# A change to a kernel

A Trainium2 kernel in raw Bass for eight cores. Each change is traced through the code before it is run; then its result is given, and at the end why.

## The inputs

From the reference program:

~~~python
D_MODEL = 1024
BATCH = 8
SEQ = 8192
DEPTH = 1
DEC_BATCH = 16
DEC_SEQ = 32
PAST_LEN = 2048
CHUNK = 64
SGU_CHUNK = 128
N_SGU_HEADS = 4
SGU_WIDTH = D_MODEL // 2
SGU_HEAD_DIM = SGU_WIDTH // N_SGU_HEADS
N_CONV_GROUPS = 4
CONV_WIDTH = D_MODEL // 2
CONV_K = 3
MIX_WIDTH = SGU_WIDTH + CONV_WIDTH
IN_PROJ = 2 * SGU_WIDTH + 3 * CONV_WIDTH
N_MEM = 256
N_MEM_HEADS = 4
MEM_HEAD_DIM = D_MODEL // N_MEM_HEADS
D_FF = -(-8 * D_MODEL // (3 * 256)) * 256
ALPHA = (2.0 * DEPTH) ** 0.25
BETA = (8.0 * DEPTH) ** -0.25
LN_EPS = 1e-5
kernel_name = 'hybrid_sgu_shortconv_memxattn_step'
def setup_inputs(seed: int = 0) -> dict:
    key = jax.random.key(seed)
    ks = iter(jax.random.split(key, 40))
    nrm = lambda shape, scale: jax.random.normal(next(ks), shape, jnp.float32) * scale
    gain = lambda shape: 1.0 + nrm(shape, 0.01)
    L = DEPTH
    return {
        'x_prompt': nrm((BATCH, SEQ, D_MODEL), 1.0),
        'x_sample': nrm((DEC_BATCH, DEC_SEQ, D_MODEL), 1.0),
        'cache_mem_k': nrm((L, DEC_BATCH, N_MEM, N_MEM_HEADS, MEM_HEAD_DIM), 1.0),
        'cache_mem_v': nrm((L, DEC_BATCH, N_MEM, N_MEM_HEADS, MEM_HEAD_DIM), BETA),
        'state_conv': nrm((L, DEC_BATCH, CONV_K - 1, CONV_WIDTH), 1.0),
        'mem_prompt': nrm((BATCH, N_MEM, D_MODEL), 1.0),
        'w_in': nrm((L, D_MODEL, IN_PROJ), D_MODEL ** -0.5),
        'sgu_ln_g': gain((L, N_SGU_HEADS, SGU_HEAD_DIM)),
        'sgu_ln_b': nrm((L, N_SGU_HEADS, SGU_HEAD_DIM), 0.01),
        'w_s': nrm((L, N_SGU_HEADS, SGU_CHUNK, SGU_CHUNK), SGU_CHUNK ** -0.5),
        'b_s': gain((L, N_SGU_HEADS, SGU_CHUNK)),
        'w_conv': nrm((L, CONV_K, CONV_WIDTH), CONV_K ** -0.5),
        'w_out': nrm((L, MIX_WIDTH, D_MODEL), BETA * MIX_WIDTH ** -0.5),
        'ln_mix_g': gain((L, D_MODEL)),
        'ln_mix_b': nrm((L, D_MODEL), 0.01),
        'w_q': nrm((L, D_MODEL, D_MODEL), D_MODEL ** -0.5),
        'w_mem_k': nrm((L, D_MODEL, D_MODEL), D_MODEL ** -0.5),
        'w_mem_v': nrm((L, D_MODEL, D_MODEL), BETA * D_MODEL ** -0.5),
        'w_mem_o': nrm((L, D_MODEL, D_MODEL), BETA * D_MODEL ** -0.5),
        'ln_mem_g': gain((L, D_MODEL)),
        'ln_mem_b': nrm((L, D_MODEL), 0.01),
        'w_gate': nrm((L, D_MODEL, D_FF), D_MODEL ** -0.5),
        'w_up': nrm((L, D_MODEL, D_FF), D_MODEL ** -0.5),
        'w_down': nrm((L, D_FF, D_MODEL), BETA * D_FF ** -0.5),
        'ln_ffn_g': gain((L, D_MODEL)),
        'ln_ffn_b': nrm((L, D_MODEL), 0.01),
    }
~~~

## The kernel

This version passes the check below. Parts that the changes do not touch are left out, as marked.

~~~python
import contextlib
import numpy as np
import concourse.bass as bass
import concourse.mybir as mybir
from concourse.bass_utils import run_bass_kernel_spmd
F32 = mybir.dt.float32
BF16 = mybir.dt.bfloat16
FP16 = mybir.dt.float16
AF = mybir.ActivationFunctionType
ALU = mybir.AluOpType
AX = mybir.AxisListType
D = 1024
DFF = 2816
ALPHA = 2.0 ** 0.25
EPS = 1e-5
ROOT = 0.5 ** 0.5
NCORES = 8
SEVEN = (1, 2, 6, 7, 5, 3, 4)
PLACE = {i: k for k, i in enumerate(SEVEN)}
# ... lines 20 to 27 stand in the diff
    def __init__(self):
        self.now = None
        self.source = {}
        self.awaits = {}
    def enter(self, engine, stg):
        self.now = (engine, stg)
    def signalled(self, event):
        if self.now is not None:
            self.source[event] = self.now
            self.awaits.setdefault(self.now, set())
    def awaited(self, event):
        if self.now is not None:
            self.awaits.setdefault(self.now, set()).add(event)
class Sig:
# ... lines 42 to 49 left out
    def up(self, *key):
        assert key not in self.count, key
        self.n += self.step
        self.count[key] = self.n
        self.journal.signalled((self.name, key))
        return self.sem, self.step
    def at(self, *key):
        self.journal.awaited((self.name, key))
        return self.sem, (1 if self.known is None else self.known[key])
# ... lines 59 to 99 left out
def weave(first, second):
    def spent(x):
        return x[1] if x[0] is None else cost(x[0])
    out = []
    ta = sum(spent(x) for x in first) or 1.0
    tb = sum(spent(x) for x in second) or 1.0
    a = b = 0.0
    i = j = 0
    while i < len(first) or j < len(second):
        if j >= len(second) or (i < len(first) and a / ta <= b / tb):
            out.append(first[i])
            a += spent(first[i])
            i += 1
        else:
            out.append(second[j])
            b += spent(second[j])
            j += 1
    return [x for x in out if x[0] is not None]
# ... lines 118 to 121 left out
LATE = {"vector": {"C": 0.9}, "scalar": {"C": 1.9, "sc": 0.8}}
# ... lines 123 to 135 left out
def stages_out(u):
    out = []
    for s in range(4):
        out += [(("o", u, 0, s), 0.0), (("st", u, "ln1", s, 0), DELAY["st"])]
    for s in range(4):
        out.append((("o", u, 1, s), 0.0))
        out += norm_steps(u, "ln1", s)
    for s in range(4):
        out += [lag(LAGS["x1t"][s]), (("x1t", u, s), 0.0)]
    return out
def stages_att(u):
    out = []
    late = []
    for n in range(2):
        for s in range(4):
            out += [(("sc", u, n, s), 0.0), (("sn", u, n, s), DELAY["sn"])]
            late.append((n, s))
            if len(late) > 2:
                out.append((("pt", u) + late[-3], 0.0))
    return out
def stages_val(u):
    out = [(("g", u, 0, 0), 0.0), (("st", u, "ln2", 0, 0), DELAY["st"]), (("pt", u, 1, 2), 0.0), (("g", u, 0, 1), 0.0),
           (("st", u, "ln2", 1, 0), DELAY["st"]), (("pt", u, 1, 3), 0.0)]
    for s in (2, 3):
        out += [(("g", u, 0, s), 0.0), (("st", u, "ln2", s, 0), DELAY["st"])]
    for s in range(4):
        out.append((("g", u, 1, s), 0.0))
        out += norm_steps(u, "ln2", s)
    return out
def stages_next(u, v):
    out = []
    for s in range(4):
        if v is not None:
            out += [(("v", v, s), 0.0), (("vn", v, s), DELAY["vn"])]
    if v is not None:
        out += stages_mix(v, (0,))
    return out + [(("x2t", u, s), 0.0) for s in range(4)]
def share(stages, part):
    total = sum(cost(x[0]) for x in stages)
    at, n = 0.0, 0
# ... lines 176 to 201 left out
def stages_dn(t):
    out = []
    for i in SEVEN:
        for g in range(3):
            out.append((("dn", t, i, g), 0.0))
# ... lines 207 to 211 left out
LANES = {
    "tensor": {"F": ("gu", "dn", "ga", "up", "pg", "pd"), "E": ("x1t", "x2t")},
    "vector": {"F": ("gu", "qm", "hs", "s2", "s4", "T", "up", "pg", "fm", "fd", "dn", "pd"), "N": ("st", "lm", "la", "lb"), "S": ("sc", "sn"),
               "V": ("v", "vn")},
    "scalar": {"E": ("x1t", "x2t"), "C": ("xin", "C"), "V": ("vn",), "X": ("x16",), "S": ("sc",), "P": ("pt",), "G": ("gu",),
               "Q": ("qs", "ga", "pg")},
    "gpsimd": {"V": ("v",), "L": ("lm",), "H": ("hs",), "Q": ("qs",), "W": ("gl", "dl")},
    "sync": {"F": ("gu", "dn", "fd", "fm", "fl"), "Y": ("ys", "xr")},
}
# ... lines 221 to 231 stand in the diff
          ("vector", "s4"): -1.9, ("vector", "sn"): -2.1, ("scalar", "C"): 4.6, ("scalar", "xin"): -1.0, ("scalar", "vn"): -5.0,
          ("scalar", "x1t"): -1.4}
# ... lines 234 to 240 stand in the diff
        return cost(stg)
    if engine == "vector" and stg[0] == "dn":
        return {1: 1.38, 2: 2.75, 6: 1.38, 5: 4.1, 3: 2.75, 4: 2.75}.get(stg[2], 0.0) if stg[3] == 2 else 0.05
    if engine == "vector" and stg[0] == "gu":
        return 0.69 if stg[3] in (2, 5, 4) else 0.02
# ... lines 246 to 250 left out
    for engine, stg in journal.awaits:
# ... lines 252 to 268 left out
    at = {e: {lane: 0 for lane in by} for e, by in lanes.items()}
# ... lines 270 to 307 left out
        t, _, lane, stg = best[e]
# ... lines 309 to 322 left out
def program(NT, known, orders):
# ... lines 324 to 326 left out
    S = "S"
    def din(name, shape, dt=F32):
        return nc.dram_tensor(name, shape, dt, kind="ExternalInput").ap()
    def dout(name, shape, dt=F32):
        return nc.dram_tensor(name, shape, dt, kind="ExternalOutput").ap()
# ... lines 332 to 362 left out
    with contextlib.ExitStack() as st:
# ... lines 364 to 381 left out
        snap = T("snap", [128, 4, 2, 2, 256], F32)
        lng = [T("lng%d" % i, [128, D], F32) for i in range(2)]
        lnb = [T("lnb%d" % i, [128, D], F32) for i in range(2)]
        late = T("late", [128, 2 * D], F32)
# ... lines 386 to 462 left out
        GROUPS = ((0, 1, 2), (3, 4, 5), (6, 7, 8), (9, 10))
        FORMS = [(k, c) for g in GROUPS for k in "gd" for c in g]
        def summed(k, c, i, n):
            o = (FORMS.index((k, c)) % 2) * 4096 + FSLOT[i] * 1024
            return form[:, o:o + n]
        def written(k, c, i):
            return d_form[FSLOT[i]][FORMS.index((k, c)) % 2]
        def rewritten(k, c, i):
            k2, c2 = FORMS[FORMS.index((k, c)) - 2]
            return written(k2, c2, i).at(k2, c2, FSLOT[i])
        DSLOT = (6, 2, 3)
        def dslot(c):
            return fslot(DSLOT[c % 3])
# ... lines 476 to 478 left out
        def sig(name, step=1):
            sigs[name] = Sig(st.enter_context(nc.semaphore(name)), None if known is None else known[name], step, name, journal)
            return sigs[name]
        mps, fps = sig("mps"), sig("fps")
        s_xT, s_x2T, s_PT, s_vb, s_xin, s_acc, s_exp, s_x16 = [sig("a_" + n) for n in ("xT", "x2T", "PT", "vb", "xin", "acc", "exp", "x16")]
        s_snap, s_silu, s_copy = sig("a_snap"), sig("a_silu"), sig("a_copy")
        s_vst, s_vnm, s_cx, s_conv, s_tb, s_mix = [sig("v_" + n) for n in ("vst", "vnm", "cx", "conv", "tb", "mix")]
# ... lines 486 to 492 stand in the diff
        d_mo = [sig("d_mo%d" % i, 16) for i in range(RM)]
        d_fo = [sig("d_fo%d" % i, 16) for i in range(3)]
        d_fd = [sig("d_fd%d" % i, 16) for i in range(3)]
        d_x = [sig("d_x%d" % i, 16) for i in range(10)]
        d_y = [sig("d_y%d" % i, 16) for i in range(9)]
        d_xt = [sig("d_xt%d" % i, 16) for i in range(2)]
        d_xt1 = [sig("d_xt1_%d" % i, 16) for i in range(2)]
        d_xts = sig("d_xts", 16)
        d_ck = [sig("d_ck%d" % i, 16) for i in range(2)]
        d_mem = sig("d_mem", 16)
        d_c = [sig("d_c%d" % i, 16) for i in range(6)]
        d_ln = [sig("d_ln%d" % i, 16) for i in range(3)]
        d_kvo = [sig("d_kvo%d" % i, 16) for i in range(2)]
        d_wmo, d_vs = sig("d_wmo", 16), sig("d_vs", 16)
        d_form = [[sig("d_form%d_%d" % (i, p), 16) for p in range(2)] for i in range(4)]
        d_pg = [sig("d_pg%d" % i, 16) for i in range(3)]
        d_plain = [sig("d_plain%d" % i, 16) for i in range(3)]
        d_out = sig("d_out", 16)
        BM = Banks(banks[4:8], None if known is None else known["BM"],
                   {"xt": s_xT, "v": s_vb, "xin": s_xin, "C": s_cx, "sg": s_tb, "u": s_mix, "B": s_mix, "o": s_res, "x1t": s_xT,
                    "sc": s_exp, "pt": s_PT, "g": s_res, "x2t": s_x2T, "cst": s_dc, "mt": s_copy, "kv": s_dc, "kt": s_copy,
# ... lines 514 to 577 left out
        def fdone(t, k):
            if k < 39:
                return fps.at(t, "gu", *GUSEQ[min(2 * k + 1, 76)])
            i, g = divmod(k - 39, 3)
            return fps.at(t, "dn", SEVEN[i], g)
        ORDER = [(("const",), 0.0)]
        for u, n in ((0, 4), (S, 1), (1, 4)):
            for s in range(n):
                ORDER += [(("v", u, s), 0.0), (("vn", u, s), 3.2)]
            if u == 0:
                ORDER.append((("cst",), 0.0))
        for m in range(4):
            for u, v in ((0, None), (S, 0), (1, S), (None, 1)):
                if u is not None:
# ... lines 592 to 599 stand in the diff
                    ORDER += [(("o", u, n, s), 0.0)] + (norm_steps(u, "ln1", s, False) if n else [(("st", u, "ln1", s, 0), 1.3)])
                if n and u == 0:
                    ORDER += [(("x16", S, "ln1", 0), 0.0), (("x1t", S, 0), 0.0), (("x16", 0, "ln1", 0), 0.5)]
        turns = [(0, 0), (0, 1), (0, 2), (0, 3), (1, 0), (1, 1), (1, 2), (1, 3)]
        def turning(kind, li, i):
            x = [((kind,) + turns[i], 0.0)]
            return x + ([(("x16", turns[i + 2][0], li, turns[i + 2][1]), 0.5)] if i + 2 < len(turns) else [])
        ORDER.append((("x16", 0, "ln1", 1), 0.5))
# ... lines 608 to 615 stand in the diff
            for kh in range(2):
                ORDER += [(("fa", 0, n, kh, r), 0.0) for r in range(4)]
            ORDER += [(("pt", S, n, i), 0.0) for i in range(2)]
        pair = [(u, n, s) for n in range(2) for u in (0, 1) for s in range(4)]
        for i, x in enumerate(pair):
# ... lines 621 to 656 left out
        for g in range(4):
            late = [(("fl", 0), 0.5)]
            for c in GROUPS[g]:
                if c == 0:
                    first += gated(0, 0)
                    x = [y for i in range(4, 8) for y in [lag(0.5)] + turning("x2t", "ln2", i)]
                    first += weave(gated(0, 1), x)
# ... lines 664 to 666 left out
                if g == 3:
                    late += rest + [(("fl", c - 8), 0.5)]
                    first.append((("fm", c), 1.0))
                else:
                    first += rest + [(("fm", c), 1.0)] + ([(("gl", GNEXT[c]), 1.0)] if c in GNEXT else [])
            first += downs(0, g, 4)
            rest = downs(S, g, 1) + downs(1, g, 4)
            if g == 3:
                late += rest + [(("fl", 3), 0.5)]
                first += [(("fd", c), 0.0) for c in GROUPS[g]]
            else:
                first += rest + [(("fd", c), 0.0) for c in GROUPS[g]] + [(("dl", c), 0.5) for c in GROUPS[g + 1]]
        first += last_norm(0, 4) + [(("xr", 2, s), 8.0 + s) for s in range(4)]
        n = share(first, EARLY_PART)
# ... lines 681 to 688 stand in the diff
            line = [(("T", t), DELAY["T"])] + stages_gu(t, more) + stages_dn(t)
            if more:
                n = share(line, MAIN_PART)
                ORDER += weave(line[:n], stages_mix(u, (1, 2, 3)) + stages_out(u) + stages_att(u) + stages_val(u))
                ORDER += weave(line[n:], stages_next(u, u + 1 if u + 1 < NT else None))
            else:
                ORDER += line
        for v, n in ((LAST, 4), (S, 1)):
            if v == LAST or NT == 1:
                for s in range(n):
                    ORDER += [(("lm", v, "ln3", s), 2.5), (("la", v, "ln3", s), 3.0), (("lb", v, "ln3", s), 4.0), (("ys", v, s), 6.0)]
# ... lines 700 to 703 left out
        for stg, delay in ORDER:
# ... lines 705 to 707 left out
        def before(stg, later, gap=0.02):
# ... lines 709 to 711 left out
        for i, stg in enumerate(COPIED[2:]):
            w = ("x16", stg[1], "ln1" if stg[0] == "x1t" else "ln2", stg[2])
            when[w] = max(when[w], when[COPIED[i]] + 0.3)
        for stg, _ in reversed(ORDER):
# ... lines 716 to 724 left out
        for stg, _ in ORDER:
# ... lines 726 to 734 left out
        for i, stg in enumerate(TAKERS[:-4]):
# ... lines 736 to 738 left out
        def due(engine):
            late = LATE.get(engine, {})
            return {stg: t + i * 1e-6 + (0.0 if len(stg) > 1 and stg[1] in (0, S, 1) else late.get(stg[0], 0.0)) for i, (t, stg) in enumerate(LINE)}
        DUE = {e: due(e) for e in ("tensor", "vector", "scalar", "gpsimd", "sync")}
        for i, (stg, _) in enumerate(ORDER):
# ... lines 744 to 800 left out
        def tensor_program(e):
# ... lines 802 to 829 left out
            for stg in walk("tensor"):
# ... lines 831 to 836 left out
                if kind == "cst":
                    e.wait_ge(*d_c[4].at("gb"))
                    e.wait_ge(*d_c[3].at("bs"))
                    e.wait_ge(*s_pc.at("ones"))
# ... lines 841 to 846 left out
                    e.matmul(b[:, :], lhsT=one_sb[0:1, :], rhs=bs_sb[0:1, :], start=False, stop=True,
                             skip_group_check=True).then_inc(*mps.up(0, "cst", 3))
# ... lines 849 to 854 left out
                    e.matmul(b[:, 0:256], lhsT=one_sb[0:1, :], rhs=bss_sb[0:1, :], start=False, stop=True,
                             skip_group_check=True).then_inc(*mps.up(0, "cst", 4))
# ... lines 857 to 897 left out
                elif kind == "o":
# ... lines 899 to 902 left out
                    e.wait_ge(*s_mix.at(u, "B", 3))
# ... lines 904 to 910 left out
                elif kind == "x1t":
                    if u in (0, S):
                        e.wait_ge(*s_dc.at("identb"))
                    e.wait_ge(*s_x16.at(u, "ln1", stg[2]))
# ... lines 915 to 934 left out
                elif kind == "q":
                    dh, rh = stg[2:]
                    if dh == 0 and rh == 0:
                        e.wait_ge(*s_xT.at(S, "x1t", 0))
# ... lines 939 to 946 left out
                    if rh == 1:
                        x.then_inc(*fps.up(S, "q", dh))
                elif kind == "wq":
                    dh, rh, dp = stg[2:]
# ... lines 951 to 962 left out
                elif kind == "fa":
                    n, kh, r = stg[2:]
                    if n == 0 and kh == 0 and r == 0:
                        e.wait_ge(*s_copy.at(0, "wq", 1, 1, 1))
                        e.wait_ge(*s_dc.at(0, "kv", 0, 1, 1))
# ... lines 968 to 974 left out
                elif kind == "fg":
                    n, kh, r = stg[2:]
                    if n == 0 and kh == 0 and r == 0:
                        e.wait_ge(*s_dc.at(0, "kv", 1, 1, 1))
# ... lines 979 to 999 left out
                elif kind == "sc":
# ... lines 1001 to 1003 left out
                    e.wait_ge(*s_xT.at(u, "x1t", s))
# ... lines 1005 to 1051 left out
                elif kind in ("ga", "up"):
                    c, F = stg[2:]
                    mat = int(kind == "up")
                    if kind == "ga" and F == 0:
                        if u == 0:
                            e.wait_ge(*d_fo[GHOME[c]].at("gu", c))
# ... lines 1058 to 1076 left out
                elif kind == "pd":
                    g, n, s = stg[2:]
                    if n == 0 and s == 0:
                        if u == 0:
                            for c in GROUPS[g]:
                                e.wait_ge(*d_fd[c % 3].at("dn", c))
# ... lines 1083 to 1095 left out
                elif kind == "gu":
# ... lines 1097 to 1102 left out
                    if i == 1:
                        if c >= 2:
                            e.wait_ge(*s_snap.at(t, c - 2, 3))
                        elif t == 2:
                            e.wait_ge(*s_res.at(S, "pd", 3, 1, 0))
                            e.wait_ge(*s_res.at(1, "pd", 3, 1, 3))
                        else:
                            e.wait_ge(*s_res.at(t - 1, "dn", 3, c))
                        if c == 0:
                            e.wait_ge(*s_x2T.at(t, "x2t", 1))
                    elif i == 2:
                        if c >= 2:
                            e.wait_ge(*s_add.at(t, c - 2, 4))
                        elif t > 2:
                            e.wait_ge(*s_res.at(t - 1, "dn", 4, c))
# ... lines 1118 to 1135 left out
                    r.then_inc(*fps.up(t, "gu", c, i))
                elif kind == "dn":
# ... lines 1138 to 1146 left out
                    elif i == 7 and g == 0:
                        e.wait_ge(*s_s3.at(t, 5))
# ... lines 1149 to 1152 left out
                    for j in range(2):
                        b = banks[j] if i in (1, 6, 5, 3) else banks[2 + j]
                        if g == 0:
# ... lines 1156 to 1159 left out
                            elif i == 6:
                                e.wait_ge(*s_res.at(t, "dn", 1, j))
                            elif i == 7:
                                e.wait_ge(*s_res.at(t, "dn", 2, j))
                            elif i == 5:
                                e.wait_ge(*s_res.at(t, "dn", 6, j))
                            elif i == 3:
                                e.wait_ge(*s_res.at(t, "dn", 5, j))
                            else:
                                e.wait_ge(*s_res.at(t, "dn", 7, j))
# ... lines 1170 to 1177 left out
                        if j == 1 or g == 2:
                            r.then_inc(*(fps.up(t, "dnj", i, 0) if j == 0 else fps.up(t, "dn", i, g)))
                elif kind == "tail":
                    for w, (h, nr, v) in enumerate(((halo_s, 4, S), (halo_p, 2, u))):
                        e.wait_ge(*s_hout.at(v, 3))
# ... lines 1183 to 1187 left out
        def vector_program(e):
            def tt(out, a, b, op, s, *key):
                e.tensor_tensor(out=out, in0=a, in1=b, op=op).then_inc(*s.up(*key))
# ... lines 1191 to 1199 left out
            for stg in walk("vector"):
# ... lines 1201 to 1206 left out
                if kind == "const":
                    e.wait_ge(*s_pc.at("identf"))
                    e.tensor_copy(out=identb[:], in_=identf[:]).then_inc(*s_dc.up("identb"))
                    e.tensor_copy(out=identh[:], in_=identf[:]).then_inc(*s_dc.up("identh"))
                    e.wait_ge(*s_pc.at("bmask"))
# ... lines 1212 to 1220 left out
                elif kind == "cst":
                    e.wait_ge(*mps.at(0, "cst", 3))
                    e.tensor_copy(out=Bsb[:].rearrange("p h i -> p (h i)"), in_=BM.of(0, "cst", 3)[:]).then_inc(*s_dc.up(0, "cst", 3))
                    e.wait_ge(*mps.at(0, "cst", 4))
                    e.tensor_copy(out=Bss[:].rearrange("p h i -> p (h i)"), in_=BM.of(0, "cst", 4)[:, 0:256]).then_inc(*s_dc.up(0, "cst", 4))
# ... lines 1226 to 1239 left out
                elif kind == "vn":
# ... lines 1241 to 1243 left out
                    e.wait_ge(*s_pw.at(u, "v", s_))
                    e.scalar_tensor_tensor(out=rsv[q][0:SP, 2, :], in0=mvv[q][0:SP, :, 0], scalar=-1.0, in1=rsv[q][0:SP, 1, :],
                                           op0=ALU.mult, op1=ALU.mult).then_inc(*s_vnm.up(u, s_))
                elif kind == "C":
# ... lines 1248 to 1254 left out
                    if past(u, m, 2):
                        e.wait_ge(*s_conv.at(*past(u, m, 2), 1))
                        e.wait_ge(*s_hout.at(*past(u, m, 2)))
# ... lines 1258 to 1296 left out
                elif kind in ("o", "g"):
# ... lines 1298 to 1301 left out
                    else:
                        e.wait_ge(*s_x16.at(u, "ln1", s))
                    e.wait_ge(*ps.at(*key))
                    addres(pool.of(*key), u, s, n, SP, True, key)
                elif kind == "st":
                    li, s, n = stg[2:]
                    if li == "ln3":
                        e.wait_ge(*s_res.at(u, "pd", 3, n, s))
                    else:
                        e.wait_ge(*s_res.at(u, "o" if li == "ln1" else "g", n, s))
# ... lines 1312 to 1328 left out
                elif kind == "lb":
# ... lines 1330 to 1333 left out
                    e.wait_ge(*s_pw.at(u, li, s))
# ... lines 1335 to 1348 left out
                elif kind == "sn":
                    k2 = stg[2:]
                    q = psoft(u, *k2)
                    e.wait_ge(*s_exp.at(u, "sc", *k2))
                    e.reciprocal(out=smx[q][0:SP, 4:6], in_=smx[q][0:SP, 2:4]).then_inc(*s_rin.up(u, *k2))
                    e.wait_ge(*s_rin.at(u, *k2))
                    if u == S:
                        tt(smx[q][0:SP, 4:6], smx[q][0:SP, 4:6], bmask[:, k2[0], :], ALU.mult, s_rin, u, "mask", *k2)
                        e.wait_ge(*s_rin.at(u, "mask", *k2))
# ... lines 1358 to 1360 left out
                    x.then_inc(*s_P.up(u, *k2))
                elif kind == "up":
# ... lines 1363 to 1365 left out
                    if c and c % 3 == 0 and F == 0:
                        e.wait_ge(*fps.at(u, "pd", c // 3 - 1, 1, 3))
                    tt(hT[:, hslot(u, c, F), :], BF.of(*key)[:], sgx[F], ALU.mult, s_hq, *key)
                elif kind == "pg":
                    c = stg[2]
                    e.wait_ge(*s_silu.at(*key))
                    tt(hT_s.rearrange("p (f c) t -> p f c t", f=2)[:, :, c, :], BF.of(*key)[:, 128:256].rearrange("p (f t) -> p f t", f=2),
                       sg_s[:, 0:128].rearrange("p (f t) -> p f t", f=2), ALU.mult, s_hq, *key)
                elif kind == "fm":
                    c = stg[1]
                    g = gslot(c)
                    b11, b12, b21, b22 = [g[:, j].rearrange("p k a n -> p (k a n)") for j in range(4)]
# ... lines 1378 to 1383 stand in the diff
                        elif c == 1 and i == 5:
                            e.wait_ge(*d_kvo[0].at(1, 1, 0))
                            e.wait_ge(*d_kvo[1].at(1, 1, 1))
                            e.wait_ge(*fps.at(S, "sc", 1, 1))
                        if i == 5:
                            tt(summed("g", c, 5, 1024), b12, b22, ALU.add, s_sum, "g", c, 5)
                        elif i == 6:
                            e.wait_ge(*s_sum.at("g", c, 5))
                            tt(summed("g", c, 6, 1024), summed("g", c, 5, 1024), b11, ALU.subtract, s_sum, "g", c, 6)
                        elif i == 7:
                            tt(summed("g", c, 7, 1024), b11, b12, ALU.subtract, s_sum, "g", c, 7)
# ... lines 1395 to 1419 stand in the diff
                    if g:
                        e.wait_ge(*s_res.at(u, "pd", g - 1, n, s))
                    else:
                        e.wait_ge(*s_x16.at(u, "ln2", s))
                    addres(BF.of(*key), u, s, n, SP, g == 0, key)
                elif kind == "T":
                    t = u
                    b11, b12, b21, b22 = x2T[:, 0:4, 0:256], x2T[:, 0:4, 256:512], x2T[:, 4:8, 0:256], x2T[:, 4:8, 256:512]
                    e.wait_ge(*s_x2T.at(t, "x2t", 3))
                    if t == 2:
                        e.wait_ge(*fps.at(S, "pd", 3, 1, 0))
                    tt(Tb[:, 0], b12, b11, ALU.subtract, s_T, t, 1)
                    e.wait_ge(*s_T.at(t, 1))
                    tt(Tb[:, 1], b22, Tb[:, 0], ALU.subtract, s_T, t, 2)
                    tt(b12, b22, b12, ALU.subtract, s_T, t, 3)
                    e.wait_ge(*s_T.at(t, 2))
                    tt(Tb[:, 2], b21, Tb[:, 1], ALU.subtract, s_T, t, 4)
                elif kind == "gu":
                    t, c, i = stg[1:]
                    if i in (2, 5, 4):
# ... lines 1440 to 1442 left out
                        e.wait_ge(*fps.at(t, "gu", c, i))
                        e.wait_ge(*s_snap.at(t, c, j))
                        tt(x, b[:].rearrange("p (a t) -> p a t", a=2), x, ALU.add, s_add, t, c, i)
                elif kind == "qm":
# ... lines 1447 to 1450 left out
                    e.wait_ge(*s_gu.at(t, p, q))
# ... lines 1452 to 1461 left out
                elif kind == "dn":
                    t, i, g = stg[1:]
                    if g == 2:
                        for j in range(2):
                            e.wait_ge(*fps.at(t, "dnj" if j == 0 else "dn", i, 0 if j == 0 else 2))
# ... lines 1467 to 1469 left out
                            elif i == 2:
                                e.wait_ge(*s_res.at(t, "dn", 1, j))
# ... lines 1472 to 1479 left out
                            elif i == 4:
                                e.wait_ge(*s_res.at(t, "dn", 6, j))
                                addres(banks[2 + j], t, 2 + j, 0, 128, False, (t, "dn", 4, j))
                        for j in range(2):
                            if i == 5:
                                e.wait_ge(*s_res.at(t, "dn", 5, j))
                                addres(banks[2 + j], t, 2 + j, 1, 128, False, (t, "dn", 7, j))
                        for j in range(2):
                            if i in (2, 5, 3, 4):
                                e.wait_ge(*s_res.at(t, "dn", 7 if i == 5 else i, j))
                                stats("ln3", t, j if i in (2, 3) else 2 + j, 1 if i in (5, 3) else 0, 128)
                elif kind == "s2":
                    t, k = stg[1:]
                    f0 = slice(4 * k, min(4 * k + 4, 11))
                    if k == 0:
                        e.wait_ge(*fps.at(t, "dn", 1, 2))
                        e.wait_ge(*s_hs.at(t, "X", 5))
                        e.wait_ge(*s_s3.at(t, 5))
                    tt(hT[:, f0, 0:256], Xb[:, f0, :], hT[:, f0, 0:256], ALU.subtract, s_hs, t, "S2", k)
                elif kind == "s4":
# ... lines 1500 to 1502 left out
                    if k == 0:
                        e.wait_ge(*fps.at(t, "dn", 2, 2))
# ... lines 1505 to 1510 left out
        def scalar_program(e):
# ... lines 1512 to 1515 left out
            for stg in walk("scalar"):
# ... lines 1517 to 1526 left out
                elif kind == "x2t":
# ... lines 1528 to 1533 left out
                    elif u not in (0, S) and s == 0:
                        e.wait_ge(*fps.at(u - 1, "gu", 10, 4))
# ... lines 1536 to 1545 left out
                elif kind == "vn":
# ... lines 1547 to 1553 left out
                    for d in homes:
                        for h in range(4):
                            hs = slice(h * 128, (h + 1) * 128)
# ... lines 1557 to 1561 left out
                elif kind == "xin":
                    m = stg[2]
                    e.wait_ge(*ps.at(*key))
                    if past(u, m):
                        e.wait_ge(*s_cx.at(past(u, m)[0], "C", past(u, m)[1]))
                    copy(xin[:, 0:Tn], pool.of(*key)[:, 0:Tn], s_xin, *key)
                elif kind == "C":
# ... lines 1569 to 1574 left out
                    e.wait_ge(*s_hin.at(u, m))
                    if past(u, m):
                        e.wait_ge(*s_mix.at(past(u, m)[0], "B", past(u, m)[1]))
# ... lines 1578 to 1584 left out
                elif kind == "q":
                    dh, rh = stg[2:]
                    if rh == 1:
                        e.wait_ge(*fps.at(S, "q", dh))
                        copy(o16_s[:, dh * 512:(dh + 1) * 512], BF.of(S, "q", dh)[0:64, :], s_copy, S, "q", dh, scale=1.0 / 16.0)
                elif kind == "wq":
                    dh, rh, dp = stg[2:]
# ... lines 1592 to 1645 left out
                elif kind == "gu":
                    t, c, i = stg[1:]
                    if i in (1, 6, 5, 3):
                        q = {1: 0, 6: 2, 5: 3, 3: 1}[i]
                        e.wait_ge(*fps.at(t, "gu", c, i))
# ... lines 1651 to 1671 left out
        def gpsimd_program(e):
# ... lines 1673 to 1687 left out
            def gload(c):
# ... lines 1689 to 1695 left out
                else:
# ... lines 1697 to 1699 left out
                    e.wait_ge(*s_sum.at("g", b, 3))
                    e.wait_ge(*d_pg[GHOME[b]].at("g", b, 4))
                e.dma_start(out=gblock(c), in_=w_gu[c]).then_inc(*d_fo[GHOME[c]].up("gu", c))
            def dload(c):
                if c == 0:
                    e.wait_ge(*fps.at(S, "pv", 1))
                elif c < 3:
                    e.wait_ge(*mps.at(0, "fg", 1, 1, 3))
                    e.wait_ge(*fps.at(S, "g", 1, 0))
# ... lines 1709 to 1717 stand in the diff
                if u is not None and kind not in ("fm", "fd", "gl", "dl", "fl"):
                    SP, ns, Tn = size(u)
                if kind == "gl":
# ... lines 1721 to 1726 stand in the diff
                    e.dma_start(out=xT_s.rearrange("p k t -> p (k t)"), in_=xst).then_inc(*d_xts.up())
                    load(0)
                    e.wait_ge(*s_pc.at("idz"))
                    e.affine_select(out=identf[:], in_=identf[:], compare_op=ALU.not_equal, fill=1.0, base=0, pattern=[[-1, 128]],
                                    channel_multiplier=1).then_inc(*s_pc.up("identf"))
                    load(1)
                    e.memset(bmask[:], 0.0).then_inc(*s_pc.up("bmask"))
                    e.memset(one_sb, 1.0).then_inc(*s_pc.up("ones"))
                    e.memset(mhalf[:], -0.5).then_inc(*s_pc.up("mhalf"))
                    e.memset(halo_p[:], 0.0).then_inc(*s_pc.up("halo"))
# ... lines 1737 to 1741 left out
                elif kind == "v":
# ... lines 1743 to 1745 left out
                    if u == 0 and s == 0:
                        e.wait_ge(*s_pc.at("mhalf"))
# ... lines 1748 to 1750 left out
                    e.tensor_tensor(out=rsv[q][0:SP, 1, :], in0=rsv[q][0:SP, 0, :], in1=mhalf[0:SP, :], op=ALU.pow).then_inc(*s_pw.up(u, "v", s))
                elif kind == "C":
# ... lines 1753 to 1761 left out
                    elif u > 0:
                        e.wait_ge(*s_hout.at(u - 1, m))
                    else:
                        e.wait_ge(*s_pc.at("halo"))
                    e.tensor_copy(out=c3[:, :, 0:2], in_=hal).then_inc(*s_hin.up(u, m))
                elif kind == "cv":
# ... lines 1768 to 1772 left out
                    e.wait_ge(*s_cx.at(u, "C", m))
                    e.wait_ge(*s_hin.at(u, m))
                    e.tensor_copy(out=ho, in_=c3[:, :, Lg:Lg + 2]).then_inc(*s_hout.up(u, m))
# ... lines 1776 to 1781 left out
                elif kind == "lm":
# ... lines 1783 to 1785 left out
                    e.tensor_tensor(out=m[:, 3:4], in0=m[:, 2:3], in1=mhalf[0:SP, 0:1], op=ALU.pow).then_inc(*s_pw.up(u, li, s))
                elif kind == "qs":
# ... lines 1788 to 1791 left out
                    e.tensor_tensor(out=snap[:, q, 1, 0:nf, :], in0=snap[:, q, 1, 0:nf, :], in1=snap[:, q, 0, 0:nf, :],
                                    op=ALU.mult).then_inc(*s_gu.up(t, p, q))
                elif kind == "hs":
# ... lines 1795 to 1797 left out
                    e.tensor_tensor(out=hT[:, f0, 256:512], in0=hT[:, f0, 0:256], in1=hT[:, f0, 256:512], op=ALU.subtract).then_inc(*s_s3.up(t, p))
# ... lines 1799 to 1809 left out
        def sync_program(e):
# ... lines 1811 to 1830 left out
            for stg in walk("sync"):
# ... lines 1832 to 1863 left out
                elif kind == "kv":
                    w, n, dp = stg[2:]
                    e.wait_ge(*s_copy.at(0, "kv", w, n, dp))
# ... lines 1867 to 1869 left out
                elif kind == "fm":
                    c = stg[1]
                    if c == 8:
                        e.wait_ge(*fps.at(1, "up", 7, 1))
                        e.wait_ge(*fps.at(S, "pg", 7))
                        e.wait_ge(*s_sum.at("g", 7, 3))
# ... lines 1876 to 1878 left out
                    e.wait_ge(*d_fo[GHOME[c]].at("gu", c))
# ... lines 1880 to 1882 left out
                    for i in (5, 6, 7, 3):
                        e.wait_ge(*s_sum.at("g", c, i))
                        q = GPOS[(c, i)]
                        e.dma_start(out=wscG[q // 2][:, (q % 2) * 1024:(q % 2 + 1) * 1024],
                                    in_=summed("g", c, i, 1024)).then_inc(*written("g", c, i).up("g", c, FSLOT[i]))
                elif kind == "fd":
                    c = stg[1]
                    e.wait_ge(*d_fd[c % 3].at("dn", c))
                    for i, F, n in ((1, 0, 0), (2, 1, 0), (3, 1, 1)):
# ... lines 1892 to 1898 stand in the diff
                    if stg[1] == 0:
                        formed(e)
                        kept(e)
                    for n in ((3,), (4, 5), (0, 1), (6, 2))[stg[1]]:
                        if n in DSLOT:
# ... lines 1904 to 1910 stand in the diff
                            e.wait_ge(*fps.at(1, "up", c, 1))
                            e.wait_ge(*fps.at(S, "pg", c))
                            e.wait_ge(*s_sum.at("g", c, 3))
                        fload(n)
                elif kind == "gu":
# ... lines 1916 to 1922 left out
                elif kind == "dn":
# ... lines 1924 to 1997 left out
def make_in_maps(inputs, NT):
# ... lines 1999 to 2013 left out
    gu = np.stack([f(inputs[n][0]).reshape(2, 4, 128, 11, 2, 128) for n in ("w_gate", "w_up")], 6)
# ... lines 2015 to 2059 left out
~~~

## The check

Each version is built for the chip and then run in the instruction-level simulator with its race detector on. The run must end, and the outputs must be finite and agree with the reference within bounds. A version can fail by a data race, a semaphore race, a deadlock, NaN or inf, wrong values, a read of memory that it has not written, or a refusal by the build. The simulator fills memory that was never written with NaN and refuses most reads of bytes that still belong to an earlier tile.

## Change 1, to the kernel above

~~~diff
--- before.py
+++ after.py
@@ -20,8 +20,8 @@
 FSLOT = {5: 0, 6: 1, 7: 2, 3: 3, 4: 3}
 PIECES = ["v0", "v1", "x0", "b0", "x1", "b1", "x2", "b2", "x3", "b3", "o00", "o01", "o10", "o11",
           "a00", "a01", "a10", "a11", "g00", "g01", "g10", "g11"]
-OPENING = ["v0", "v1", "x0", "b0", "mk00", "mk01", "x1", "b1", "mk10", "mk11", "x2", "b2", "x3", "b3", "o00", "o01", "o10", "o11",
-           "q00", "q01", "mv00", "mv01", "q10", "q11", "mv10", "mv11"]
+OPENING = ["v0", "v1", "x0", "b0", "mk00", "mk01", "x1", "b1", "mk10", "mk11", "x2", "b2", "mv00", "mv01", "x3", "b3", "mv10", "mv11",
+           "o00", "o01", "o10", "o11", "q00", "q01", "q10", "q11"]
 RM = 5
 RF = 7
 class Journal:
@@ -221,11 +221,11 @@
 SPENT = {
     "vector": {"v": 1.95, "vn": 0.2, "C": 0.72, "cv": 1.5, "sg": 0.75, "u": 0.69, "B": 0.69, "o": 0.69, "g": 0.69, "st": 0.69, "lm": 0.45, "la": 1.34,
                "lb": 1.28, "sc": 0.69, "sn": 0.85, "gu": 0.69, "qm": 0.69, "hs": 0.42, "s2": 0.69, "s4": 0.69, "T": 2.75, "up": 0.69, "pg": 0.25,
-               "fm": 3.0, "fd": 1.7, "kv": 0.62, "pd": 0.69, "const": 2.0, "cst": 1.5},
+               "fm": 3.0, "kv": 0.62, "pd": 0.69, "const": 2.0, "cst": 1.5},
     "scalar": {"xt": 1.03, "x1t": 1.03, "x2t": 1.03, "x16": 1.05, "vn": 1.85, "xin": 0.6, "C": 0.7, "sc": 1.35, "pt": 0.6, "gu": 0.6, "qs": 0.6,
                "ga": 0.6, "pg": 0.28, "fm": 3.1, "kv": 0.6, "kt": 1.03, "fa": 0.6, "fg": 0.6, "wq": 1.03, "mt": 1.03, "q": 0.6, "qt": 0.6,
                "kts": 1.03, "pv": 0.6, "ot": 0.6},
-    "gpsimd": {"v": 1.2, "C": 0.3, "cv": 0.3, "lm": 1.6, "hs": 1.0, "B": 4.0, "qs": 1.2},
+    "gpsimd": {"fd": 5.2, "v": 1.2, "C": 0.3, "cv": 0.3, "lm": 1.6, "hs": 1.0, "B": 4.0, "qs": 1.2},
     "sync": {},
 }
 URGENT = {("vector", "la"): 3.0, ("vector", "lb"): 3.0, ("vector", "st"): 7.0, ("vector", "lm"): 1.5, ("vector", "vn"): -2.9, ("vector", "dn"): 9.5,
@@ -234,7 +234,7 @@
 WINDOW = {"tensor": 0.05, "vector": 0.1, "scalar": 0.2, "gpsimd": 0.1, "sync": 0.1}
 AHEAD = 26.0
 EARLY_PART = 0.05
-LATE_PART = 0.6
+LATE_PART = 0.5
 MAIN_PART = 0.85
 def spent(engine, stg):
     if engine == "tensor":
@@ -486,7 +486,7 @@
         s_res, s_st, s_mv, s_ve, s_lnA, s_ln = [sig("v_" + n) for n in ("res", "st", "mv", "ve", "lnA", "ln")]
         s_max, s_rin, s_P, s_T, s_add, s_hq, s_hs = [sig("v_" + n) for n in ("max", "rin", "P", "T", "add", "hq", "hs")]
         s_dc, s_sum = sig("v_const"), sig("v_sum")
-        s_pw, s_hin, s_hout, s_s3, s_gu, s_pc = [sig("p_" + n) for n in ("pw", "hin", "hout", "s3", "gu", "const")]
+        s_pw, s_hin, s_hout, s_s3, s_gu, s_pc, s_dsum = [sig("p_" + n) for n in ("pw", "hin", "hout", "s3", "gu", "const", "dsum")]
         d_m = [sig("d_m%d" % i, 16) for i in range(RM)]
         d_ms = [sig("d_ms%d" % i, 16) for i in range(RM)]
         d_f = [sig("d_f%d" % i, 16) for i in range(RF)]
@@ -592,8 +592,8 @@
                     ORDER += [(("xin", u, m), 0.0), (("C", u, m), 0.0)] + ([(("cv", 0, m), 2.8)] if u == 0 else [])
                 if v is not None:
                     ORDER += ([(("cv", v, m), 0.0)] if v != 0 else []) + [(("sg", v, m), 0.0), (("u", v, m), 0.0), (("B", v, m), 0.0)]
-                if u in (1, None) and m < 2:
-                    ORDER += [(("kv", 0, 0, m, int(u is None)), 0.0)]
+                if u in (1, None):
+                    ORDER += [(("kv", 0, m // 2, m % 2, int(u is None)), 0.0)]
         for n in range(2):
             for u, ns in ((S, 1), (0, 4), (1, 4)) if n else ((0, 4), (1, 4), (S, 1)):
                 for s in range(ns):
@@ -608,8 +608,7 @@
         for dh in range(2):
             for rh in range(2):
                 ORDER += [(("q", S, dh, rh), 0.0), (("wq", 0, dh, rh, 0), 0.0), (("wq", 0, dh, rh, 1), 0.0)]
-                for i in range(2):
-                    ORDER += turning("x1t", "ln1", dh * 4 + rh * 2 + i) + ([(("kv", 0, 1, dh, i), 0.0)] if rh else [])
+                ORDER += [x for i in range(2) for x in turning("x1t", "ln1", dh * 4 + rh * 2 + i)]
         ORDER += [(("qt", S), 0.0)]
         for n in range(2):
             ORDER += [x for i in range(2) for x in ((("sc", S, n, i), 0.0), (("sn", S, n, i), 2.5))]
@@ -681,8 +680,7 @@
         ORDER += first[:n] + weave(first[n:], stages_in(2) + stages_mix(2, (0, 1)))
         n = share(late, LATE_PART)
         ORDER += weave(late[:n], stages_mix(2, (2, 3)))
-        ORDER += weave(late[n:], stages_out(2) + stages_att(2) + stages_val(2))
-        ORDER += stages_next(2, 3)
+        ORDER += weave(late[n:], stages_out(2) + stages_att(2) + stages_val(2) + stages_next(2, 3))
         for t in range(2, NT):
             u = t + 1
             more = u < NT
@@ -1378,6 +1376,8 @@
                     e.wait_ge(*d_fo[GHOME[c]].at("gu", c))
                     if c == 0:
                         e.wait_ge(*fps.at(1, "g", 1, 3))
+                    if c > 1 and FORMS[FORMS.index(("g", c)) - 2][0] == "d":
+                        e.wait_ge(*s_dsum.at("d", FORMS[FORMS.index(("g", c)) - 2][1], 4))
                     for i in (5, 6, 7, 3):
                         if c > 1:
                             e.wait_ge(*rewritten("g", c, i))
@@ -1395,25 +1395,6 @@
                         else:
                             e.wait_ge(*s_sum.at("g", c, 6))
                             tt(summed("g", c, 3, 1024), b21, summed("g", c, 6, 1024), ALU.subtract, s_sum, "g", c, 3)
-                elif kind == "fd":
-                    c = stg[1]
-                    w = dslot(c)
-                    e.wait_ge(*d_fd[c % 3].at("dn", c))
-                    b11, b12, b21, b22 = w[:, 0:512], w[:, 512:1024], w[:, 1024:1536], w[:, 1536:2048]
-                    def made(i):
-                        return summed("d", c, i, 512)
-                    for i in (5, 6, 7, 4):
-                        e.wait_ge(*rewritten("d", c, i))
-                        if i == 5:
-                            tt(made(5), b12, b11, ALU.subtract, s_sum, "d", c, 5)
-                        elif i == 6:
-                            e.wait_ge(*s_sum.at("d", c, 5))
-                            tt(made(6), b22, made(5), ALU.subtract, s_sum, "d", c, 6)
-                        elif i == 7:
-                            tt(made(7), b22, b12, ALU.subtract, s_sum, "d", c, 7)
-                        else:
-                            e.wait_ge(*s_sum.at("d", c, 6))
-                            tt(made(4), b21, made(6), ALU.subtract, s_sum, "d", c, 4)
                 elif kind == "pd":
                     g, n, s = stg[2:]
                     e.wait_ge(*fps.at(*key))
@@ -1709,9 +1690,11 @@
                 else:
                     e.wait_ge(*fps.at(1, "pd", c // 3 - 1, 1, 3))
                     e.wait_ge(*fps.at(S, "pd", c // 3 - 1, 1, 0))
-                    e.wait_ge(*s_sum.at("d", c - 3, 4))
+                    e.wait_ge(*s_dsum.at("d", c - 3, 4))
                     e.wait_ge(*d_plain[c % 3].at(c - 3))
                 e.dma_start(out=dslot(c), in_=w_down[c]).then_inc(*d_fd[c % 3].up("dn", c))
+            def less(out, a, b, *key):
+                e.tensor_tensor(out=out, in0=a, in1=b, op=ALU.subtract).then_inc(*s_dsum.up(*key))
             for stg in walk("gpsimd"):
                 kind = stg[0]
                 u = stg[1] if len(stg) > 1 else None
@@ -1721,6 +1704,28 @@
                     gload(stg[1])
                 elif kind == "dl":
                     dload(stg[1])
+                elif kind == "fd":
+                    c = stg[1]
+                    w = dslot(c)
+                    e.wait_ge(*d_fd[c % 3].at("dn", c))
+                    b11, b12, b21, b22 = w[:, 0:512], w[:, 512:1024], w[:, 1024:1536], w[:, 1536:2048]
+                    def made(i):
+                        return summed("d", c, i, 512)
+                    k2, c2 = FORMS[FORMS.index(("d", c)) - 2]
+                    if k2 == "g":
+                        e.wait_ge(*s_sum.at("g", c2, 3))
+                    for i in (5, 6, 7, 4):
+                        e.wait_ge(*rewritten("d", c, i))
+                        if i == 5:
+                            less(made(5), b12, b11, "d", c, 5)
+                        elif i == 6:
+                            e.wait_ge(*s_dsum.at("d", c, 5))
+                            less(made(6), b22, made(5), "d", c, 6)
+                        elif i == 7:
+                            less(made(7), b22, b12, "d", c, 7)
+                        else:
+                            e.wait_ge(*s_dsum.at("d", c, 6))
+                            less(made(4), b21, made(6), "d", c, 4)
                 elif kind == "const":
                     xrows(0)
                     e.memset(identf[:], 0.0).then_inc(*s_pc.up("idz"))
@@ -1892,7 +1897,7 @@
                         e.dma_start(out=wscD[PLACE[i] * 3 + c // 4][:, (c % 4) * 512:(c % 4 + 1) * 512],
                                     in_=dslot(c)[:, F * 1024 + n * 512:F * 1024 + (n + 1) * 512]).then_inc(*d_plain[c % 3].up(*((c,) if i == 3 else (c, i))))
                     for i in (5, 6, 7, 4):
-                        e.wait_ge(*s_sum.at("d", c, i))
+                        e.wait_ge(*s_dsum.at("d", c, i))
                         e.dma_start(out=wscD[PLACE[i] * 3 + c // 4][:, (c % 4) * 512:(c % 4 + 1) * 512],
                                     in_=summed("d", c, i, 512)).then_inc(*written("d", c, i).up("d", c, FSLOT[i]))
                 elif kind == "fl":
@@ -1904,7 +1909,7 @@
                             c = {6: 9, 2: 10, 3: 8}[n]
                             e.wait_ge(*fps.at(1, "pd", c // 3, 1, 3))
                             e.wait_ge(*fps.at(S, "pd", c // 3, 1, 0))
-                            e.wait_ge(*s_sum.at("d", c, 4))
+                            e.wait_ge(*s_dsum.at("d", c, 4))
                             e.wait_ge(*d_plain[c % 3].at(c))
                         else:
                             c = 10 if n < 2 else 9
~~~

### Trace

1. Hunks in the diff's order.
 - `OPENING`: mv00..mv11 move ahead of o and q pieces (ring `RM = 5`).
 - `SPENT`: fd leaves vector and becomes 5.2 on gpsimd.
 - `LATE_PART` 0.6 to 0.5 (order).
 - New semaphore `s_dsum`, gpsimd.
 - `ORDER`: kv with w=1 moves into the mixing loop for m=2,3.
 - The q/wq loop loses its kv stages.
 - `stages_next(2, 3)` is woven into `late[n:]`.
 - Vector fm gains a wait on `s_dsum`.
 - Vector fd block removed.
 - `dload` waits on `s_dsum`, and helper `less` is added.
 - Gpsimd fd block added, touching `form` and `dslot`.
 - Sync fd and fl wait on `s_dsum`.

2. Opening pieces against stages. The loop gives `kv(0, m // 2, m % 2, ·)`: m=0 (0,0), m=1 (0,1), m=2 (1,0), m=3 (1,1). `OPENING` gives x0 b0 mk00 mk01, x1 b1 mk10 mk11, x2 b2 mv00 mv01, x3 b3 mv10 mv11. The orders agree in first, middle and last trips. q00 q01 q10 q11 then match dh, rh = 00, 01, 10, 11. Eight kv stages existed before (four for w=0, four for w=1) and eight exist now. No key is produced twice, so `assert key not in self.count` stays quiet.

3. Could kv with w=1 be read too early, or its staging be overwritten? The reader `fg` waits `s_dc.at(0, "kv", 1, 1, 1)`, still the last w=1 key in `ORDER`. Per dp the sequence remains 00, 01, 10, 11. The fm stage at c=1 waits `d_kvo[0].at(1, 1, 0)` and `d_kvo[1].at(1, 1, 1)`, still the last kv stores. The lines that place the w=1 destination and any sharing of it are left out. Printed lines show no conflict.

4. `FORMS` by hand: g0 0, g1 1, g2 2, d0 3, d1 4, d2 5, g3 6, g4 7, g5 8, d3 9, d4 10, d5 11, g6 12, g7 13, g8 14, d6 15, d7 16, d8 17, g9 18, g10 19, d9 20, d10 21. The half of `form` is the index mod 2, so each entry overwrites the one two places earlier.

5. Does gpsimd fd overwrite form bytes that VectorE still reads? d0 follows g1, d1 follows g2, d3 follows g4, d4 follows g5, d6 follows g7, d7 follows g8, d9 follows g9, d10 follows g10. All have k2 == "g", so `e.wait_ge(*s_sum.at("g", c2, 3))` runs before the first write. The form 3 instruction is g's last on that semaphore, and it reads form 6; its increment covers both internal reads. `rewritten("d", c, i)` covers the DMA that read the bytes. Forms 4 and 3 both use `FSLOT` 3, and `written` indexes by that slot. Closed by those two waits.

6. d after d: d2 over d0, d5 over d3, d8 over d6. d2 form 5 overwrites what d0 form 6 read. d0 form 4 waited `s_dsum.at("d", c, 6)` earlier on the same engine, so that read had ended. d2 form 6 overwrites what d0 form 4 read; it waits `s_dsum.at("d", 2, 5)`. Counts are four per c in the order 0, 1, 2: d0 form 4 is 4, d1 ends at 8, d2 form 5 is 9. Reaching 9 needs every earlier increment. Form 7 is read by DMA only; form 4's bytes likewise, both under `rewritten`.

7. Reads after writes inside fd. Form 6 reads `made(5)` after waiting `s_dsum` for 5, and form 4 reads `made(6)` after waiting for 6. The Trainium skill's GPSIMD page says consecutive Pool instructions are no barrier between cores and that a completion semaphore is needed; here the waits are present, and the partitions also match. Operands lie in SBUF, with no PSUM operand, which that page forbids. Subtraction by `tensor_tensor` is already used on this engine at `hs`.

8. Vector g after gpsimd d. g3 takes over d1, g4 d2, g6 d4, g7 d5, g9 d7, g10 d8. In each, `s_dsum.at("d", c2, 4)` is waited, which covers the writes and the internal reads; the last is form 4, which reads form 6. The d forms are 512 wide and g forms 1024, so bytes 512 onward carry an older g. For g7 these are g4's: d3 waited g4's DMA and d5 came after d3, so the wait on d5 carries that order. g0 and g1 are outside `c > 1` and have no d before them. g2, g5 and g8 follow g0, g3 and g6 on VectorE itself. In the old order, the same semaphore gave VectorE's own completions; form g6 waits `s_sum` of g5 in the same way as step 6.

9. `dslot` users. Gpsimd fd waits `d_fd[c % 3].at("dn", c)` before reading. `dload(c)` for c=3 waits `s_dsum.at("d", 0, 4)`, the last reader of d0, plus the pd matmuls and `d_plain`. Final refills: n=3 takes c=8 (8 % 3 = 2, slot 3), n=6 takes 9 (slot 6), n=2 takes 10 (slot 2); each waits `s_dsum` form 4. Sync's form stores wait `s_dsum` at each i. No printed wait still asks `s_sum` for a "d" key; `gload` and sync fm ask only for "g".

10. Could a semaphore race arise on `d_form`, whose `rewritten` waits are now on two engines? For one slot and parity, the increment of entry k is issued after the sum of k, and that sum came after the wait for entry k-2. The next increment cannot come before that wait. The chain g1, d0, d2, g4, d3 holds it across engines. `s_dsum` is raised by gpsimd alone.

11. Could gpsimd block itself? `LANES` lists gl and dl in "W" and not fd, so fd is ordered relative to dl by the planner. dl(3) awaits fd(0), and the journal records it through `at` and `up`. The planner body is left out. In `ORDER` itself fd of group g precedes dl of group g+1, and g3's wait on d1 points to an earlier stage, so the data graph has no cycle.

12. `stages_next(2, 3)` woven earlier. x2t of u=2 goes over `x2T` and v of 3 takes BM banks, banks[4:8], while pd and gated use BF. The x2t lines before `elif u not in (0, S) and s == 0` are left out, as is the guard for u=2. Ordering between engines comes from awaited keys; all keys are produced once whatever the weave. `gu` at t=2 still waits `s_res.at(S, "pd", 3, 1, 0)` and `s_res.at(1, "pd", 3, 1, 3)`, and T waits `fps.at(S, "pd", 3, 1, 0)`. No break is shown.

13. Semaphores: one more on a total of roughly 125, against the 256 on the core, of which some are reserved. Vector's fd removal takes only waits re-created on gpsimd.

14. Weighing: the riskiest new access is the gpsimd write of d0 form 5 over g1 form 5, closed by `s_sum.at("g", c2, 3)` and `rewritten`; its counterpart g3 over d1 is closed by the new vector wait. The remaining doubt rests in the unprinted aliases of the earlier kv and x2t stages. The forecast is a pass.

Verdict before the run: it passes the check (chance of passing: 77 in 100).

### Result

The version passed the check. It also gave the right result on a Trainium2 chip.

## Why change 1 passed

A near version failed with a data race:

~~~text
RaceCondition: Single-core race (core 0)
WRITE(snap) without proper synchronization with prior op READ(snap) which is Pool instruction #140, but this WRITE is only synchronized with Pool instructions through #139.
Prior Instruction I-41181 :  PL TensorTensor out=[dt.float16@snap_set+1024:[[8192, 128], [1, 512]]] in=[dt.float16@fring_set+5632:[[14336, 128], [1, 512]], dt.float16@snap_set:[[8192, 128], [1, 512]]] op=AluOpType.subtract  update:S[p_dsum]++1
[cut]
~~~

From that version to this one:

~~~diff
--- before.py
+++ after.py
@@ -235,5 +235,5 @@
 AHEAD = 26.0
 EARLY_PART = 0.05
-LATE_PART = 0.6
+LATE_PART = 0.5
 MAIN_PART = 0.85
 def spent(engine, stg):
@@ -681,6 +681,5 @@
         n = share(late, LATE_PART)
         ORDER += weave(late[:n], stages_mix(2, (2, 3)))
-        ORDER += weave(late[n:], stages_out(2) + stages_att(2) + stages_val(2))
-        ORDER += stages_next(2, 3)
+        ORDER += weave(late[n:], stages_out(2) + stages_att(2) + stages_val(2) + stages_next(2, 3))
         for t in range(2, NT):
             u = t + 1
@@ -1378,4 +1377,6 @@
                     if c == 0:
                         e.wait_ge(*fps.at(1, "g", 1, 3))
+                    if c > 1 and FORMS[FORMS.index(("g", c)) - 2][0] == "d":
+                        e.wait_ge(*s_dsum.at("d", FORMS[FORMS.index(("g", c)) - 2][1], 4))
                     for i in (5, 6, 7, 3):
                         if c > 1:
@@ -1711,4 +1712,7 @@
                     def made(i):
                         return summed("d", c, i, 512)
+                    k2, c2 = FORMS[FORMS.index(("d", c)) - 2]
+                    if k2 == "g":
+                        e.wait_ge(*s_sum.at("g", c2, 3))
                     for i in (5, 6, 7, 4):
                         e.wait_ge(*rewritten("d", c, i))
~~~

The easiest place to break is the hand-over of a half of `form` between two engines. `rewritten` waits only for the DMA that stored one form, and that DMA waited only for the sum that wrote it. It does not cover a later sum that reads the same bytes.

The near version shows this. Its message names the Pool subtract that writes at element 1024, reads `snap_set` from 0 and raises `p_dsum`: `less(made(6), b22, made(5), "d", c, 6)` in the even half. The operand at 5632 is `b22` of ring slot 2 (2 × 2048 + 1536), so c is 1, 4 or 7. The unnamed write is likely VectorE's `summed("g", c, 5, 1024)` for g3, g6 or g9. Its wait on the form 5 store reaches Pool through #139, the sum of form 5, and not #140.

Here fm first waits `e.wait_ge(*s_dsum.at("d", FORMS[FORMS.index(("g", c)) - 2][1], 4))`. Form 4 is the last Pool sum of that c and itself waited for form 6, so all its reads are over. In the other direction `e.wait_ge(*s_sum.at("g", c2, 3))` does the same before d0, d1, d3, d4, d6, d7, d9 and d10; that direction alone is not run. In the kernel before the change both kinds of sum ran on VectorE, so its own order and its `s_sum` waits held them. The rule comes from the code and the message.

The trace in hindsight. The forecast was right. Step 8 decided it, with the wait on `s_dsum` form 4 before g3, g4, g6, g7, g9 and g10 reuse d bytes; step 5 closes the mirror case. The index table of step 4 recounts correctly, as do the four increments per c and the value 9 in step 6. One unit slips in step 8: the older g lies from element 512 of each form onward, which is byte 1024 in 16-bit data, not byte 512; its conclusion stands. Step 3 rested on left-out lines for the w=1 destination, step 11 on the left-out planner, and step 12 on the left-out x2t guard. The pass settles those doubts for this build: no deadlock and no race was reported, and the chip run gave the right result.

To carry over. When a chain of sums that share a buffer moves to another engine, check that each overwrite on either engine waits for the last sum that reads the old bytes. The wait for the DMA that stored them reaches no further than the sum that wrote them, where that DMA waited only for that sum.
